# Two-layer hybrid-attention transformer trunk with adaptive normalisation and gated feed-forward

A Trainium2 kernel in Tile, and a series of changes to it. Each change is traced through the code, then its result is given.

The kernel runs two layers over 1024 tokens in two halves `X` of 512. Each layer projects a half, runs its sliding-window, `SB` and latent attention steps, projects the result out and applies a gated feed-forward block. Work is written as lists of costed steps, and `merge` interleaves two lists while keeping the order inside each. Fp32 operands are split into high and low parts, and `mm3` sums three products in PSUM tiles of tags such as `B` and `D`. SBUF tiles rotate through tags such as `g4`, `g2`, `whl` and `wraw`, and operands pass between stages through DRAM tiles of pool `dr`; Tile orders each reader after the writes that the code traced before it.

## The inputs

The reference program's inputs, by name, type and shape:

~~~text
x: float32 [1, 1024, 1024]
c: float32 [1, 1024]
positions: int32 [1, 1024]
rel_table: float32 [32, 6]
norm1_g: float32 [2, 1024]
norm2_g: float32 [2, 1024]
w_ada: float32 [2, 1024, 6144]
b_ada: float32 [2, 6144]
w_in: float32 [2, 1024, 1824]
mla_cq_g: float32 [2, 256]
w_uq: float32 [2, 256, 576]
mla_ckv_g: float32 [2, 128]
w_ukv: float32 [2, 128, 768]
mla_qn_g: float32 [2, 96]
mla_kn_g: float32 [2, 96]
sw_qn_g: float32 [2, 64]
sw_kn_g: float32 [2, 64]
sw_sinks: float32 [2, 6]
w_out: float32 [2, 1024, 1024]
w_up: float32 [2, 1024, 5632]
conv_w: float32 [2, 3, 5632]
conv_b: float32 [2, 5632]
w_down: float32 [2, 2816, 1024]
~~~

## The kernel

This version passes the check below. Parts that the changes do not touch are left out, as marked.

~~~python
import math
from contextlib import ExitStack
import numpy as np
import concourse.bass as bass
import concourse.tile as tile
from concourse import bass_utils, mybir
from concourse.masks import make_identity
from concourse._compat import with_exitstack
F32 = mybir.dt.float32
F32R = mybir.dt.float32r
BF16 = mybir.dt.bfloat16
I32 = mybir.dt.int32
AF = mybir.ActivationFunctionType
ALU = mybir.AluOpType
AX = mybir.AxisListType
PSUM = bass.MemoryType.PSUM
DRAM = bass.MemoryType.DRAM
P = 128
S = 1024
D = 1024
NB = S // P
KB = D // P
DEPTH = 2
NF = 22
EPS = 1e-6
NEG = -1e30
G4 = 25
G2 = 11
W5 = 4
WHL = 8
WRAW = 3
HP = 60
LA_M = 3
LA_SB = 1
LA_SW = 2
KA = 4
KN = 1
KS = 25
WSW = 2.0
WSB = 2.2
UPD = 1
C_N1, C_N2, C_BADA, C_CW, C_CB = 0, 8, 16, 64, 196
C_CQG, C_CKVG, C_QN, C_KN, C_SQ, C_SK = 240, 242, 243, 244, 245, 246
NCOL = 247
R_QR, R_KR, R_SINK = 0, 32, 64
NROW = 70
@with_exitstack
def hybrid_trunk(ctx, tc, x, cT, pos, rel, w_ada, w_sbqk, w_g3, w_g1, w_g2, w_uq, w_ukv,
                 w_out, w_up, w_down, cols, rows, onehot, invf, out, dbg=None):
    nc = tc.nc
    dbg = dbg or {}
    const = ctx.enter_context(tc.tile_pool(name="const", bufs=1))
    sml = ctx.enter_context(tc.tile_pool(name="sml", bufs=2))
    big = ctx.enter_context(tc.tile_pool(name="big", bufs=G4))
    wp = ctx.enter_context(tc.tile_pool(name="wp", bufs=WHL))
    ps = ctx.enter_context(tc.tile_pool(name="ps", bufs=2, space=PSUM))
    dr = ctx.enter_context(tc.tile_pool(name="dr", bufs=1, space=DRAM))
    act, dve, pool, pe = nc.scalar, nc.vector, nc.gpsimd, nc.tensor
    def g4(shape, dt=F32, name="g"):
        return big.tile(shape, dt, tag="g4", name=name)
    def g2(shape, dt=F32, name="h"):
        return big.tile(shape, dt, tag="g2", bufs=G2, name=name)
    def w5(shape, dt=F32, name="w"):
        return big.tile(shape, dt, tag="w5", bufs=W5, name=name)
    def psA(name="pa"):
        return ps.tile([P, S], F32, tag="A", bufs=1, name=name)
    def psB(name="pb"):
        return ps.tile([P, 512], F32, tag="B", bufs=3, name=name)
    def psD(name="pd"):
        return ps.tile([P, 512], F32, tag="D", bufs=3, name=name)
    def mm(o, lh, rh, start, stop):
        pe.matmul(o, lh, rh, start=start, stop=stop)
    def mm3(o, lh, rh, first, last):
        mm(o, lh[0], rh[0], first, False)
        mm(o, lh[0], rh[1], False, False)
        mm(o, lh[1], rh[0], False, last)
    def f(ap):
        return ap.bitcast(F32)
    ident = const.tile([P, P], F32, name="ident")
    make_identity(nc, ident)
    identb = const.tile([P, P], BF16, name="identb")
    dve.tensor_copy(identb[:], ident[:])
    ones = const.tile([P, P], F32, name="ones")
    dve.memset(ones[:], 1.0)
    one1 = const.tile([P, 1], F32, name="one1")
# ... lines 86 to 88 left out
    for n, (step, base, cm) in enumerate(((-1, -1, 1), (-1, 0, 1), (1, 0, -1))):
        dve.memset(maskf[:], 0.0)
        pool.affine_select(out=maskf[:], in_=maskf[:], pattern=[[step, P]],
                           compare_op=ALU.is_ge, fill=NEG, base=base, channel_multiplier=cm)
        mb = const.tile([P, P], BF16, name=f"mask{n}")
        dve.tensor_copy(mb[:], maskf[:])
# ... lines 95 to 97 left out
    for l in range(DEPTH):
        ct = const.tile([P, NCOL], F32, name=f"col{l}")
        nc.sync.dma_start(ct[:], cols[l])
        colt.append(ct)
        rt = const.tile([P, NROW], F32, name=f"row{l}")
        nc.sync.dma_start(rt[:], rows[l:l + 1, :].to_broadcast([P, NROW]))
        rowt.append(rt)
    posi = const.tile([P, NB], I32, name="posi")
    nc.sync.dma_start(posi[:], pos)
    ivf = const.tile([P, 16], F32, name="ivf")
    nc.sync.dma_start(ivf[:], invf)
    sil = const.tile([P, KB], F32, name="sil")
# ... lines 110 to 116 left out
    posf = const.tile([P, NB], F32, name="posf")
    dve.tensor_copy(posf[:], posi[:])
    cosT = const.tile([P, NB, 16], F32, name="cosT")
    sinT = const.tile([P, NB, 16], F32, name="sinT")
# ... lines 121 to 124 left out
    TWO_PI = 2 * math.pi
# ... lines 126 to 128 left out
    MAGIC = 1.5 * 2 ** 23
# ... lines 130 to 140 left out
    tz = dr.tile([6, P, 384], F32, name="tz")
    def dtile(shape, dt, name):
        return dr.tile(shape, dt, name=name)
    x0 = dtile([KB, P, S], F32, "x0")
    x1 = [dtile([KB, P, 512], F32, f"x1_{X}") for X in range(2)]
    LX = [(l, X) for l in range(DEPTH) for X in range(2)]
# ... lines 147 to 154 left out
    def dma(o, i):
        o, i = (t.bitcast(F32) if t.dtype == F32R else t for t in (o, i))
        nc.sync.dma_start(o, i)
    def rsqrt(v, n):
        y = sml.tile([P, n], F32, tag=f"ry{n}", bufs=2, name="ry")
        t = sml.tile([P, n], F32, tag=f"rt{n}", bufs=2, name="rt")
        dve.tensor_scalar(y[:].bitcast(I32), v.bitcast(I32), -0.5, float(0x5F3759DF), op0=ALU.mult, op1=ALU.add)
        for it in range(3):
            dve.scalar_tensor_tensor(t[:], y[:], -0.5, y[:], op0=ALU.mult, op1=ALU.mult)
            dve.tensor_tensor(t[:], t[:], v, op=ALU.mult)
            dve.scalar_tensor_tensor(v if it == 2 else y[:], t[:], 1.5, y[:], op0=ALU.add, op1=ALU.mult)
    def after(ins, prev):
        for p in prev:
            tc.add_manual_dep(ins.ins, p.ins.name, mybir.DependencyInfo(
                mybir.DependencyClass.NoSync, mybir.DependencyReason.DATA), reason="act table order")
    def split_raw(raw, shape, name, lo_eng=None, new=None, prev=()):
        new = new or (lambda n: wp.tile(shape, F32R, tag="whl", name=n))
        hi, lo = new(f"{name}_h"), new(f"{name}_l")
        after(act.copy(hi[:], raw[:]), prev)
        (lo_eng or pool).tensor_tensor(lo[:], raw[:], f(hi[:]), op=ALU.subtract)
        return hi, lo
    def split_w(dram_ap, shape, name, lo_eng=None, new=None):
        raw = wp.tile(shape, F32, tag="wraw", bufs=WRAW, name=f"{name}_r")
        dma(raw[:], dram_ap)
        return split_raw(raw, shape, name, lo_eng, new)
    def junk():
        return sml.tile([P, 256], BF16, tag="junk", bufs=1, name="junk")
    def step(cost, fn, *args):
        return (cost, lambda: fn(*args))
    def run(steps):
        for _, fn in steps:
            fn()
    def merge(main, fill):
        tm, tf = sum(c for c, _ in main), sum(c for c, _ in fill)
        out, i, am, af = [], 0, 0.0, 0.0
        for s in main:
            out.append(s)
            am += s[0]
            while i < len(fill) and af * tm <= tf * am:
                af += fill[i][0]
                out.append(fill[i])
                i += 1
        return out + fill[i:]
    def pipeline(units, stages):
        out = []
        for t in range(len(units) + max(lag for _, lag, _ in stages)):
            for fn, lag, c in stages:
                if 0 <= t - lag < len(units):
                    out.append(step(c, fn, *units[t - lag]))
        return out
    def spread(base, fill, i0, i1):
        i0, i1 = max(i0, 0), max(i1, 0)
        return base[:i0] + [x for i in range(i0, i1 + 1) for x in
                            [s for n, s in enumerate(fill) if i0 + n * (i1 - i0) // max(len(fill), 1) == i] + base[i:i + 1]] + base[i1 + 1:]
    mods = [const.tile([P, 48], F32, name=f"mods{l}") for l in range(DEPTH)]
    amod = [const.tile([P, 16], F32, name=f"amod{l}") for l in range(DEPTH)]
    ada_acc = {}
    def ada_load(l, g, k, own):
        raw = (g4([P, 1024], name=f"ada{l}_{g}_{k}") if own else
               wp.tile([P, 1024], F32, tag="whl", name=f"ada{l}_{g}_{k}") if own is False else
               wp.tile([P, 1024], F32, tag="wraw", bufs=WRAW, name=f"ada{l}_{g}_{k}"))
        dma(raw[:], w_ada[l, k * P:(k + 1) * P, g * 1024:(g + 1) * 1024])
        return raw
    def ada_step(l, g, k, own=None, raw=None):
        raw = raw or ada_load(l, g, k, own)
        if k == 0:
            acc = ada_acc[g] = g4([P, 1024], name=f"adac{l}_{g}")
            dve.tensor_scalar(acc[:], raw[:], sil[:, 0:1], None, op0=ALU.mult)
        else:
            acc = ada_acc[g]
            dve.scalar_tensor_tensor(acc[:], raw[:], sil[:, k:k + 1], acc[:],
                                     op0=ALU.mult, op1=ALU.add)
        if k == KB - 1:
            for hf in range(2):
                q = psB(f"adat{l}_{g}_{hf}")
                for j in range(4):
                    jj = hf * 4 + j
                    pe.transpose(q[:, j * P:(j + 1) * P], acc[:, jj * P:(jj + 1) * P], ident[:])
                c0 = g * 8 + hf * 4
                m = mods[l][:, c0:c0 + 4]
                dve.tensor_reduce(m, q[:].rearrange("p (a b) -> p a b", b=P), axis=AX.X, op=ALU.add)
                dve.tensor_tensor(m, m, colt[l][:, C_BADA + c0:C_BADA + c0 + 4], op=ALU.add)
                if g in (1, 4):
                    o = (0 if g == 1 else 8) + hf * 4
                    gcol = (C_N1 if g == 1 else C_N2) + hf * 4
                    dve.scalar_tensor_tensor(amod[l][:, o:o + 4], m, 1.0, colt[l][:, gcol:gcol + 4],
                                             op0=ALU.add, op1=ALU.mult)
    def ada_steps(l, gs):
        return [(0.1, lambda g=g, k=k: ada_step(l, g, k)) for g in gs for k in range(KB)]
    xt, hs = {}, {}
    def xsl(X, k):
        return xt[X][k // 2][:, k % 2, :]
    def norm_steps(l, which, X):
        st = {}
        def sums():
            acc = g2([P, 512], name=f"nacc{l}{which}{X}")
            act.activation(acc[:], xsl(X, 0), AF.Square)
            for k in range(1, KB):
                sq = g2([P, 512], name=f"nsq{k}")
                act.activation(sq[:], xsl(X, k), AF.Square)
                dve.tensor_tensor(acc[:], acc[:], sq[:], op=ALU.add)
            q = psB(f"nms{l}{which}{X}")
            for b in range(4):
                mm(q[:, b:b + 1], acc[:, b * P:(b + 1) * P], ones[:, 0:1], True, True)
            v = sml.tile([P, 4], F32, tag="nv", name="nv")
            dve.tensor_scalar(v[:], q[:, 0:4], 1.0 / D, EPS, op0=ALU.mult, op1=ALU.add)
            rsqrt(v[:], 4)
            t = g2([P, 4, P], name="nt")
            dve.tensor_tensor(t[:], ident[:].unsqueeze(1).to_broadcast([P, 4, P]),
                              v[:].unsqueeze(2).to_broadcast([P, 4, P]), op=ALU.mult)
            r = st["r"] = psB(f"nr{l}{which}{X}")
            mm(r[:], ones[:], t[:].rearrange("p a b -> p (a b)"), True, True)
            hs[l, which, X] = ([], [])
        def pair(kp):
            hi = g4([P, 2, 512], F32R, name=f"hh{X}_{kp}")
            lo = g4([P, 2, 512], F32R, name=f"hl{X}_{kp}")
            for j in range(2):
                k = kp * 2 + j
                o = (0 if which == 1 else 8) + k
                a = amod[l][:, o:o + 1]
                o = (0 if which == 1 else 24) + k
                b = mods[l][:, o:o + 1]
                xr = g2([P, 512], name="nxr")
                dve.tensor_tensor(xr[:], xsl(X, k), st["r"][:], op=ALU.mult)
                act.activation(hi[:, j, :], xr[:], AF.Identity, scale=a, bias=b)
                if j:
                    act.activation(xr[:], xr[:], AF.Identity, scale=a, bias=b)
                else:
                    dve.tensor_scalar(xr[:], xr[:], a, b, op0=ALU.mult, op1=ALU.add)
                (dve if j else pool).tensor_tensor(lo[:, j, :], xr[:], f(hi[:, j, :]), op=ALU.subtract)
            hs[l, which, X][0].append(hi)
            hs[l, which, X][1].append(lo)
        return [(1.0, sums)] + [step(0.0, pair, kp) for kp in range(4)]
    def hslice(h, k, c0=0, n=512):
        return (h[0][k // 2][:, k % 2, c0:c0 + n], h[1][k // 2][:, k % 2, c0:c0 + n])
    def combine(o, n, targets, name):
        row0 = targets[0][0]
        oth = 64 - row0
        tmp = sml.tile([P, 384], F32, tag="otmp", name=f"otmp_{name}")
        act.copy(tmp[row0:row0 + 64, :n], o[oth:oth + 64, :n])
        for (_, ap, c, cn) in targets:
            dve.tensor_tensor(ap, o[row0:row0 + 64, c:c + cn], tmp[row0:row0 + 64, c:c + cn], op=ALU.add)
    def mix_out(l, X, fb, src):
        t = g4([P, 2, 512], F32R, name=f"mixo{fb}")
        act.copy(t[:, 0, :], src)
        pool.tensor_tensor(t[:, 1, :], src, f(t[:, 0, :]), op=ALU.subtract)
        dma(d_mix[l, X, fb][:], t[:])
    ropet = {}
    def proj(l, X):
        col, row = colt[l], rowt[l]
        st = {}
        def h():
            return hs[l, 1, X]
        def tm_block(key, wdram, n, b, evac):
            if b == 0:
                if l == 0 and X == 0 and key == "wg1":
                    st[key] = w1_first
                else:
                    st[key] = [split_w(wdram[l, kp * 256:(kp + 1) * 256, :].rearrange("(k p) n -> p k n", p=P),
                                       [P, 2, n], f"{key}{kp}", lo_eng=dve if kp % 2 else pool) for kp in range(4)]
            q = psD(f"{key}_{b}")
            for k in range(KB):
                w = st[key][k // 2]
                mm3(q[:, :n], hslice(h(), k, b * P, P), (w[0][:, k % 2, :], w[1][:, k % 2, :]), k == 0, k == KB - 1)
            evac(b, q)
        def ev1(b, q):
            if b == 0:
                st["ssl"] = sml.tile([P, 3, 4], F32, tag="ssl", name="ssl")
                st["g1"] = []
            if b % 2 == 0:
                st["g1"].append(g4([P, 2, 416], name=f"g1_{b}"))
            t = st["g1"][b // 2]
            dve.tensor_copy(t[:, b % 2, :], q[:, :416])
            j = junk()
            for s, (c0, c1) in enumerate(((0, 256), (256, 384), (384, 416))):
                act.activation(j[:, :c1 - c0], q[:, c0:c1], AF.Square, accum_out=st["ssl"][:, s, b:b + 1])
        def ev2(b, q):
            if b == 0:
                st["ssw"] = sml.tile([P, 8, 4], F32, tag="ssw", name="ssw")
                st["g2"] = []
            if b % 2 == 0:
                st["g2"].append(g4([P, 2, 512], name=f"g2_{b}"))
            t = st["g2"][b // 2]
            act.copy(t[:, b % 2, :], q[:])
            sq = g2([P, 512], name="g2sq")
            act.activation(sq[:], q[:], AF.Square)
            dve.tensor_reduce(st["ssw"][:, :, b], sq[:].rearrange("p (h d) -> p h d", d=64), axis=AX.X, op=ALU.add)
        def sb_block(m):
            wh, wl = split_w(w_sbqk[l, m], [P, KB, P], f"wsb{m}", lo_eng=dve if m % 2 else pool)
            q = psD(f"sbp{m}")
            for k in range(KB):
                mm3(q[:], (wh[:, k, :], wl[:, k, :]), hslice(h(), k), k == 0, k == KB - 1)
            t = g4([P, 2, 512], F32R, name=f"sbst{m}")
            sc = 0.125 if m < 2 else 1.0
            act.activation(t[:, 0, :], q[:], AF.Copy, scale=sc)
            dve.scalar_tensor_tensor(t[:, 1, :], q[:], sc, f(t[:, 0, :]), op0=ALU.mult, op1=ALU.subtract)
            for r in range(2):
                dma(d_sb[l, X, m][r].rearrange("(a p) n -> p a n", p=64), t[r * 64:r * 64 + 64, :, :])
        def ev3(b, q):
            if b % 2 == 0:
                st["vb"] = g4([P, 2, 4, P], F32R, name=f"vsb{b}")
# ... lines 356 to 365 left out
        def sw_rstd():
            v = st["ssw"][:]
            dve.tensor_scalar(v, v, 1.0 / 64, EPS, op0=ALU.mult, op1=ALU.add)
            rsqrt(v.rearrange("p a b -> p (a b)"), 32)
            dve.tensor_scalar(v[:, 0:6, :], v[:, 0:6, :], 0.125, None, op0=ALU.mult)
            for b in range(4):
                qk = st["g2"][b // 2][:, b % 2, :].rearrange("p (g d) -> p g d", d=64)
                (pool if b % 2 else dve).tensor_tensor(
                    qk, qk, v[:, :, b].unsqueeze(2).to_broadcast([P, 8, 64]), op=ALU.mult)
# ... lines 375 to 384 left out
        def rope_tables():
            t4 = const.tile([P, 4, NB, 32], F32, tag="ropetab", bufs=1, name="ropetab")
# ... lines 387 to 398 left out
        def rope_key():
# ... lines 400 to 402 left out
            kr2 = sml.tile([P, 2, 4, 32], F32, tag="kr2", bufs=1, name="kr2")
# ... lines 404 to 413 left out
        def lat_rstd():
            v = st["ssl"]
            dve.tensor_scalar(v[:, 0, :], v[:, 0, :], 1.0 / 256, EPS, op0=ALU.mult, op1=ALU.add)
            dve.tensor_scalar(v[:, 1, :], v[:, 1, :], 1.0 / 128, EPS, op0=ALU.mult, op1=ALU.add)
            rsqrt(v[:, 0:2, :].rearrange("p a b -> p (a b)"), 8)
        def lat_scale(b):
            t = st["g1"][b // 2]
            dve.tensor_scalar(t[:, b % 2, 0:256], t[:, b % 2, 0:256], st["ssl"][:, 0, b:b + 1], None, op0=ALU.mult)
            dve.tensor_scalar(t[:, b % 2, 256:384], t[:, b % 2, 256:384], st["ssl"][:, 1, b:b + 1], None, op0=ALU.mult)
        def lat_transpose(fb):
            t = st["lat", fb] = g4([P, 2, 512], F32R, name=f"lat{fb}")
            gc = col[:, C_CQG + fb:C_CQG + fb + 1]
            q = psB(f"latt{fb}")
            for b in range(4):
                pe.transpose(q[:, b * P:(b + 1) * P], st["g1"][b // 2][:, b % 2, fb * P:(fb + 1) * P], ident[:])
            act.activation(t[:, 0, :], q[:], AF.Copy, scale=gc)
            dve.scalar_tensor_tensor(t[:, 1, :], q[:], gc, f(t[:, 0, :]), op0=ALU.mult, op1=ALU.subtract)
        def lat_w(g):
            def whole(shape):
                t = g4([P, 2] + shape, F32R, name="wlat")
                parts = iter((t[:, 0], t[:, 1]))
                return lambda n: next(parts)
            st["wq", g] = [split_w(w_uq[l, k * P:(k + 1) * P, g * 288:(g + 1) * 288], [P, 288], f"wuq{k}",
                                   new=whole([288])) for k in range(2)]
            st["wkv", g] = split_w(w_ukv[l, :, g * 384:(g + 1) * 384], [P, 384], "wukv", new=whole([384]))
        def up_proj(g, b):
            if b == 0:
                st["ssm", g] = sml.tile([P, 4, 6], F32, tag="ssm", name="ssm")
# ... lines 442 to 446 left out
            ssm = st["ssm", g]
            bs = slice(b * P, (b + 1) * P)
            la = [st["lat", fb] for fb in range(3)]
            q = psB(f"mq{b}_{g}")
            for k in range(2):
                mm3(q[:, :288], (la[k][:, 0, bs], la[k][:, 1, bs]), st["wq", g][k], k == 0, k == 1)
            q3 = q[:, :288].rearrange("p (h d) -> p h d", d=96)
            qd = st["q", g][:, b]
            act.copy(qd, q3)
            sq = sml.tile([P, 3, 96], F32, tag="pf", bufs=2, name="msq")
            pool.tensor_tensor(sq[:], qd, qd, op=ALU.mult)
            dve.tensor_reduce(ssm[:, b, 0:3], sq[:], axis=AX.X, op=ALU.add)
            kv = psB(f"mkv{b}_{g}")
            mm3(kv[:, :384], (la[2][:, 0, bs], la[2][:, 1, bs]), st["wkv", g], True, True)
            kv3 = kv[:, :384].rearrange("p (h d) -> p h d", d=P)
            kd = st["k", g][:, b, :, 0:64]
            act.copy(kd, kv3[:, :, 0:64])
            sq = sml.tile([P, 3, 64], F32, tag="pf", bufs=2, name="msk")
# ... lines 465 to 471 left out
        def qk_apply(g):
# ... lines 473 to 479 left out
            R = v[:, :, 3:6]
# ... lines 481 to 484 left out
            R = v[:, :, 0:3]
            dve.tensor_tensor(q[:], q[:], R.unsqueeze(3).to_broadcast([P, 4, 3, 96]), op=ALU.mult)
            tmp = sml.tile([P, 4, 3, 32], F32, tag="pf", bufs=2, name="qrt")
# ... lines 488 to 494 left out
        def ml_operand(hd, qk):
# ... lines 496 to 499 left out
            for b in range(4):
                pe.transpose(q[0:nr, b * P:(b + 1) * P], src[:, b, r, 0:nr], ident[:])
            act.activation(t[0:nr, 0, :], q[0:nr, :], AF.Copy, scale=col[0:nr, gcol:gcol + 1])
            dve.scalar_tensor_tensor(t[0:96, 1, :], q[0:96, :], col[0:96, gcol:gcol + 1], f(t[0:96, 0, :]),
                                     op0=ALU.mult, op1=ALU.subtract)
            d = dst[l, X, hd]
            dma(d[0, 0:nr, :], t[0:nr, 0, :])
            dma(d[1, 0:96, :], t[0:96, 1, :])
        c1, c2, c3, cs = 4.2, 5.1, 3.9, 5.1
        G1 = [step(c1, tm_block, "wg1", w_g1, 416, b, ev1) for b in range(4)]
        G2 = [step(c2, tm_block, "wg2", w_g2, 512, b, ev2) for b in range(4)]
        SB = [step(cs, sb_block, m) for m in range(4)]
        G3 = [step(c3, tm_block, "wg3", w_g3, 384, b, ev3) for b in range(4)]
        lat = [step(0, lat_rstd), step(0, rope_key), step(0, lat_w, 0)]
        lat += [step(0, lat_scale, b) for b in range(4)]
        lat += [step(0.7, lat_transpose, fb) for fb in range(3)]
        ups = [[step(1.3, up_proj, g, b) for b in range(4)] + [step(0, qk_apply, g)] for g in range(2)]
        ops = [[step(0.8, ml_operand, 3 * g + r, qk) for r in range(3) for qk in range(2)] for g in range(2)]
        sw = [step(0, sw_rstd)] + [step(0.7, sw_operand, r) for r in range(4)]
        return G1, G2, G3 + SB, sw, lat + ups[0] + [step(0, lat_w, 1)], ops[0] + ups[1] + ops[1]
    def mixers(l, X):
        col, row = colt[l], rowt[l]
        LK = 512 * (X + 1)
        keyt = g4 if X else g2
        mix = {}
        sw = {}
        def sw_load(g):
            q = sw["q", g] = []
            for r in range(3):
                t = g2([P, 512], F32R, name=f"swq{r}{g}")
                dma(t[:], d_sw[l, X, r][g])
                q.append(t)
            k2 = sw["k", g] = g4([P, 640], F32R, name=f"swk{g}")
            kl = sw["kl", g] = g4([64, 640], F32R, name=f"swkl{g}")
            v = sw["v", g] = g4([P, 5, P], F32R, name=f"swv{g}")
            src = [(1, X, slice(P, 640), slice(0, 512))]
            if X:
                src.append((0, 0, slice(0, P), slice(384, 512)))
            for n, Y, ds, ss in src:
# ... lines 539 to 541 left out
                dma(v[:, 1:5] if n else v[:, 0:1], (d_vsw[l, Y][:] if n else d_vsw[l, Y][:, 3:4])[:, :, g, :])
            t = sw["b", g] = g4([P, 3, 256], name=f"bias{g}")
            for r in range(3):
                base = tz[g * 3 + r]
                dma(t[:, r, :], bass.AP(base.tensor, base.offset + 127, [[383, P], [1, 256]]))
            if g == 0:
                for r in range(3):
                    mix[5 + r] = g2([P, 512], name=f"mix{5 + r}")
                ns = sw["ns"] = sml.tile([P, 6], F32, tag="nsink", name="nsink")
                dve.tensor_scalar(ns[:], row[:, R_SINK:R_SINK + 6], -1.0, None, op0=ALU.mult)
        def sw_front(n, g):
            head = X == 0 and n == 0
            k0 = P if head else n * P
            W, bo = (P, P) if head else (256, 0)
            st = psA(f"sw{n}_{g}")
            s = sw["s", n, g] = g4([P, 3, 256], name=f"sws{n}_{g}")
            s3 = st[:, :768].rearrange("p (r k) -> p r k", k=256)
            ks = slice(k0, k0 + 256)
            for r in range(3):
                q_ = sw["q", g][r][:, n * P:(n + 1) * P]
                mm(s3[:, r, :], q_, sw["k", g][:, ks], r != 1, False)
                mm(s3[:, r, :], q_[0:64], sw["kl", g][0:64, ks], False, r != 0)
            sk = row[:, R_SINK + 3 * g:R_SINK + 3 * g + 3]
            m = sml.tile([P, 3], F32, tag="swm", bufs=4, name="swm")
            e = sml.tile([P, 3], F32, tag="swe", bufs=4, name="swe")
            sm = sml.tile([P, 3], F32, tag="sws", bufs=4, name="swsum")
            with tc.high_priority(HP):
                dve.tensor_tensor(s[:, :, :W], s3[:, :, :W], sw["b", g][:, :, bo:bo + W], op=ALU.add)
                dve.tensor_reduce(m[:], s[:, :, :W], axis=AX.X, op=ALU.max, negate=True)
                dve.tensor_tensor(m[:], m[:], sw["ns"][:, 3 * g:3 * g + 3], op=ALU.min)
                for r in range(3):
                    act.activation(s[:, r, :W], s[:, r, :W], AF.Exp, bias=m[:, r:r + 1],
# ... lines 574 to 579 left out
        def sw_mid(n, g):
            s = sw.pop(("s", n, g))
            sw["p", n, g] = []
            for kx in range(1 if X == 0 and n == 0 else 2):
                tp = psB(f"swp{n}_{g}_{kx}")
                for r in range(3):
# ... lines 586 to 603 left out
        SW = pipeline([(n, g) for g in range(2) for n in range(4)],
                      [(sw_front, 0, 0.7), (sw_mid, LA_SW, 0.5), (sw_back, LA_SW + 1, 0.6)])
        SW0 = [step(0, sw_load, 0)]
        SW = SW[:5] + [step(0, sw_load, 1)] + SW[5:]
# ... lines 608 to 623 left out
        def sb_front(hd, u):
            q2, k2, kl, _ = sbo[hd]
            pr = []
            for i in (2 * u, 2 * u + 1):
                L = (i + 1) * P
# ... lines 629 to 692 left out
        SB = [step(1.0 + X, sb_front, *units[i]) for i in range(LA_SB)]
# ... lines 694 to 704 left out
        SW = SW[:-4] + [step(0, sb_load, 0)] + SW[-4:]
# ... lines 706 to 720 left out
        def row_max(hd, i):
            q, kh, _, _ = mlo[hd]
            if i == 0:
                mxs[hd] = sml.tile([P, 2, 4], F32, tag="mx", name="mx")
            L = (4 * X + i + 1) * P
# ... lines 726 to 735 left out
        def max_row(hd):
            mx = mxs[hd]
            if X:
                dve.tensor_tensor(mx[:, 0], mx[:, 0], mx[:, 1], op=ALU.max)
            q = psB(f"mr{hd}")
            for i in range(4):
                pe.transpose(q[0:1, i * P:(i + 1) * P], mx[:, 0, i:i + 1], ident[:])
            act.activation(mlo[hd][0][96:97, 0, :], q[0:1, :], AF.Copy, scale=-1.0)
        def head_front(hd):
            return ([step(0.3 + 0.25 * X, row_max, hd, i) for i in range(4)] +
                    [step(0.2, max_row, hd)])
        def pv_front(hd, j):
# ... lines 748 to 759 left out
            pf = sml.tile([P, 512], F32, tag="pf", bufs=2, name="pf")
            pt = mpt[hd, j] = g4([P, 2, 512], F32R, name="mpt")
            with tc.high_priority(HP):
                act.activation(pf[:, v0:], sp[:, v0:], AF.Exp)
            if j % 2:
# ... lines 765 to 769 left out
        def pv_back(hd, j):
# ... lines 771 to 776 left out
            for i in range(max(j - 4 * X, 0), 4):
                for part in range(2):
                    mm(o[:, i * 256:(i + 1) * 256], pt[:, part, i * P:(i + 1) * P], vv,
                       j == 0 and part == 0 and i % 2 == 0,
                       j == 4 * X + i and part == 1 and i % 2 == 1)
        def pv_out(hd):
            if hd % 2 == 0:
# ... lines 784 to 786 left out
            rs = sml.tile([P, 4], F32, tag="rs4", bufs=2, name="rs4")
            dve.reciprocal(rs[:], o4[:, :, 128])
            tmp = sml.tile([P, 4, 64], F32, tag="otmp", name="otm")
# ... lines 790 to 806 left out
        allseq = [(hd, j) for hd in range(6) for j in range(nj)]
        fronts = [step(0.5, pv_front, *e) for e in allseq]
        pv = []
        for n, e in enumerate(allseq):
            if n + LA_M < len(allseq):
                pv.append(fronts[n + LA_M])
            pv.append(step(0.8, pv_back, *e))
            if e[1] == nj - 1:
                pv.append(step(0.3, pv_out, e[0]))
        per = 2 * nj + 1
        for hd in range(5, 0, -1):
            i1 = hd * per - 2 * LA_M - 3
            pv = spread(pv, head_front(hd), i1 - 8, i1)
            pv = spread(pv, [step(0, ml_load, hd)], i1 - 12, i1 - 12)
        SB = SB[:-6] + [step(0, ml_load, 0)] + SB[-6:]
        return (SW0, [(c * WSW, fn) for c, fn in SW], [(c * WSB, fn) for c, fn in SB],
                head_front(0) + fronts[:LA_M] + pv)
    last_mix = {}
    def out_proj(l, X):
        st = {"w": {}, "mix": {}}
        gate1 = mods[l][:, 16:24]
        def load():
            xt[X] = []
            for kp in range(4):
                t = g4([P, 2, 512], name=f"x_{l}_{X}_{kp}")
                src = x0[2 * kp:2 * kp + 2, :, X * 512:X * 512 + 512] if l == 0 else x1[X][2 * kp:2 * kp + 2]
                dma(t[:], src.rearrange("k p n -> p k n"))
                xt[X].append(t)
        def weights(m):
            if m < KB:
                st["w"][m] = split_w(w_out[l, m], [P, KB, P], f"wo{m}", lo_eng=dve if m % 2 else pool)
        order = (5, 6, 7, 0, 1, 2, 3, 4)
        def load_mix():
            st["mix"][4] = last_mix[X]
            for fb in order[:-1]:
                t = st["mix"][fb] = g4([P, 2, 512], F32R, name=f"mixi{fb}")
                dma(t[:], d_mix[l, X, fb][:])
        def block(m):
            weights(m + 1)
            wh, wl = st["w"].pop(m)
            q = psD(f"wo{m}")
            for n, k in enumerate(order):
                t = st["mix"][k]
                mm3(q[:], (wh[:, k, :], wl[:, k, :]), (t[:, 0, :], t[:, 1, :]), n == 0, n == KB - 1)
            dve.scalar_tensor_tensor(xsl(X, m), q[:], gate1[:, m:m + 1], xsl(X, m), op0=ALU.mult, op1=ALU.add)
        return [step(0, load), step(0, weights, 0)], [step(0, load_mix)] + [step(5.1, block, m) for m in range(KB)]
    def ffn(l):
        col = colt[l]
        gate2 = mods[l][:, 40:48]
        ups_all, done, wts = [], [], {}
        def up_w(n):
            if n < len(ups_all):
                (fi, X), gv = ups_all[n]
                key = fi, gv, n if n and ups_all[n - 1] != ((fi, 1 - X), gv) else n - 1
                if key not in wts:
                    wts[key] = split_w(w_up[l, gv * NF + fi], [P, KB, P], f"wu{fi}_{gv}",
                                       lo_eng=dve if gv and UPD else pool)
                return wts[key]
        def up(n, cv):
            wh, wl = up_w(n)
            up_w(n + 1)
            e, gv = ups_all[n]
            fi, X = e
            mb = gv * NF + fi
            h = hs[l, 2, X]
            q = psD(f"up{fi}_{gv}")
            for k in range(KB):
                mm3(q[:], (wh[:, k, :], wl[:, k, :]), hslice(h, k), k == 0, k == KB - 1)
            c = cv[e, gv] = g2([P, 512], name=f"cv{fi}_{gv}")
            cw = [col[:, C_CW + j * 44 + mb:C_CW + j * 44 + mb + 1] for j in range(3)]
            act.activation(c[:], q[:], AF.Identity, scale=cw[2], bias=col[:, C_CB + mb:C_CB + mb + 1])
            dve.scalar_tensor_tensor(c[:, 1:], q[:, :511], cw[1], c[:, 1:], op0=ALU.mult, op1=ALU.add)
            dve.scalar_tensor_tensor(c[:, 2:], q[:, :510], cw[0], c[:, 2:], op0=ALU.mult, op1=ALU.add)
            if X == 0:
                dve.tensor_copy(ubound[:, mb, :], q[:, 510:512])
            else:
                dve.scalar_tensor_tensor(c[:, 0:2], ubound[:, mb, :], cw[0], c[:, 0:2], op0=ALU.mult, op1=ALU.add)
                dve.scalar_tensor_tensor(c[:, 0:1], ubound[:, mb, 1:2], cw[1], c[:, 0:1], op0=ALU.mult, op1=ALU.add)
        def glu(g, cv, ents, joint):
            for e in g:
                act.activation(cv[e, 0][:], cv[e, 0][:], AF.Silu)
            if joint:
                pair = [w5([P, 2, 512], F32R, name=f"a{g[0][0]}") for _ in range(2)]
            for n, e in enumerate(g):
                v = cv[e, 1]
                dve.tensor_tensor(v[:], cv[e, 0][:], v[:], op=ALU.mult)
# ... lines 893 to 897 left out
        def down_w(g, wd):
            for fi, _ in g:
                if fi not in wd:
                    wd[fi] = split_w(w_down[l, fi * P:(fi + 1) * P, :], [P, D], f"wd{fi}")
        def down(g, ents, wd, X, m):
            use = [e for e in g if e[1] == X]
            ms = slice(m * P, (m + 1) * P)
            q = psD(f"dn{X}_{m}")
            for n, e in enumerate(use):
                wh, wl = wd[e[0]]
                ah, al = ents[e]
                mm3(q[:], (wh[:, ms], wl[:, ms]), (ah, al), n == 0, n == len(use) - 1)
            dve.scalar_tensor_tensor(xsl(X, m), q[:], gate2[:, m:m + 1], xsl(X, m), op0=ALU.mult, op1=ALU.add)
        def downs(g, ents):
            wd = {}
            Xs = sorted({e[1] for e in g})
            c = 1.3
            return [step(0, down_w, g, wd)] + [step(c, down, g, ents, wd, X, m) for X in Xs for m in range(KB)]
        pend = []
        def group(g):
            joint = len(g) == 4
            n0 = len(ups_all)
            cv, ents = {}, {}
            if joint:
                ups_all.extend((e, gv) for h2 in (g[:2], g[2:]) for gv in range(2) for e in h2)
            else:
                ups_all.extend((e, gv) for e in g for gv in range(2))
            ups = [step(5.1, up, n0 + i, cv) for i in range(2 * len(g))]
            if joint:
                ups.insert(4, step(0, glu, g[:2], cv, ents, True))
                ups.append(step(0, glu, g[2:], cv, ents, True))
            else:
                ups.append(step(0, glu, g, cv, ents, False))
            prev = pend.pop() if pend else []
            pend.append(downs(g, ents))
            return ups[:1] + prev[:1] + ups[1:2] + prev[1:] + ups[2:]
        def flush():
            return pend.pop()
        return group, flush, up_w
    def emit_out(X, b):
        t = g4([P, D], name=f"outt{b}")
        for kh in range(2):
            q = psD(f"outp{b}_{kh}")
            for k in range(4):
                pe.transpose(q[:, k * P:(k + 1) * P], xsl(X, kh * 4 + k)[:, b * P:(b + 1) * P], ident[:])
            (dve.tensor_copy if kh else act.copy)(t[:, kh * 512:kh * 512 + 512], q[:])
        bb = X * 4 + b
        dma(out[bb * P:(bb + 1) * P, :], t[:])
    def spill(X):
        for kp in range(4):
            dma(x1[X][2 * kp:2 * kp + 2].rearrange("k p n -> p k n"), xt[X][kp][:])
    ubound = const.tile([P, 44, 2], F32, name="ubound")
    def bias_tables():
        relt = g2([33, 6], name="relt")
        dve.memset(relt[32:33, :], 1.0)
# ... lines 953 to 957 left out
        for h in range(6):
            q = psB(f"tzp{h}")
            mm(q[:, :384], rep[:, h, :], oht[:], True, True)
            t = g2([P, 384], name="tz")
            act.copy(t[:], q[:, :384])
            dma(tz[h], t[:])
    def first_weights():
        raws = []
        for kp in range(4):
            raw = wp.tile([P, 2, 416], F32, tag="wraw", bufs=WRAW, name=f"wg1{kp}_r") if kp < WRAW else g4([P, 2, 416], name="wg1_r")
            dma(raw[:], w_g1[0, kp * 256:(kp + 1) * 256, :].rearrange("(k p) n -> p k n", p=P))
            raws.append(raw)
        return raws
    w1_raw = first_weights()
    first = [(g, k, ada_load(0, g, k, k >= 4)) for k in range(KB) for g in (0, 1)]
    sqj = g4([P, D], BF16, name="xsq")
    xss = sml.tile([P, NB], F32, tag="xss", bufs=1, name="xss")
    for b in range(NB):
        if b < 4:
            t = w5([P, KB, P], name="xT0")
            t = [t[:, 0:4], t[:, 4:8]]
        else:
            t = [g2([P, 4, P], name="xT0")[:] for _ in range(2)]
        act.activation(sqj[:], xin[b][:], AF.Square, accum_out=xss[:, b:b + 1])
        for kh in range(2):
            q = psD(f"xtp{b}_{kh}")
            for k in range(4):
                kk_ = kh * 4 + k
                pe.transpose(q[:, k * P:(k + 1) * P], xin[b][:, kk_ * P:(kk_ + 1) * P], ident[:])
            spl = act.copy(t[kh], q[:].rearrange("p (k n) -> p k n", n=P))
            dma(x0[kh * 4:kh * 4 + 4, :, b * P:(b + 1) * P].rearrange("k p n -> p k n"), t[kh])
    with tc.high_priority(HP):
        dve.tensor_scalar(xss[:], xss[:], 1.0 / D, EPS, op0=ALU.mult, op1=ALU.add)
        rsqrt(xss[:], NB)
    for b in range(NB):
        act.mul(xin[b][:], xin[b][:], xss[:, b:b + 1])
    for e in first[:8]:
        ada_step(0, *e[:2], raw=e[2])
    w1_first = [split_raw(raw, [P, 2, 416], f"wg1{kp}", pool, prev=[spl]) for kp, raw in enumerate(w1_raw)]
    for e in first[8:]:
        ada_step(0, *e[:2], raw=e[2])
    def first_half(X):
        hs[0, 1, X] = his, los = [], []
        def pair(kp):
            hi = g4([P, 2, 512], F32R, name=f"hh{X}_{kp}")
            lo = g4([P, 2, 512], F32R, name=f"hl{X}_{kp}")
            for j in range(2):
                k = kp * 2 + j
                q = psB(f"xn{k}_{X}")
                for b in range(4):
                    pe.transpose(q[:, b * P:(b + 1) * P], xin[X * 4 + b][:, k * P:(k + 1) * P], ident[:])
                a, b_ = amod[0][:, k:k + 1], mods[0][:, k:k + 1]
                xr = g2([P, 512], name="nxr")
                act.activation(hi[:, j, :], q[:], AF.Identity, scale=a, bias=b_)
                if j:
                    act.activation(xr[:], q[:], AF.Identity, scale=a, bias=b_)
                else:
                    dve.tensor_scalar(xr[:], q[:], a, b_, op0=ALU.mult, op1=ALU.add)
                (dve if j else pool).tensor_tensor(lo[:, j, :], xr[:], f(hi[:, j, :]), op=ALU.subtract)
            his.append(hi)
            los.append(lo)
        return [step(1.5, pair, kp) for kp in range(4)]
    NP_ = KA + KN
    for l in range(DEPTH):
        if l == 0:
            run(first_half(0))
            n1B = first_half(1)
            ada = ada_steps(0, range(2, 6))
        else:
            n1B = norm_steps(l, 1, 1)
            ada = []
        pA, pB = proj(l, 0), proj(l, 1)
        mA, mB = mixers(l, 0), mixers(l, 1)
        oA, oB = out_proj(l, 0), out_proj(l, 1)
        group, flush, up_w = ffn(l)
        fA = [s for p in range(NP_) for s in group([(2 * p, 0), (2 * p + 1, 0)])]
        fJ = [s for fi in range(2 * NP_, NF, 2) for s in group([(fi + i, X) for i in range(2) for X in range(2)])]
        fB = [s for p in range(NP_) for s in group([(2 * p, 1), (2 * p + 1, 1)])]
        tail = flush()
        main = pA[0] + ([step(0, bias_tables)] if l == 0 else []) + merge(pA[1] + pA[2], pA[4])
        run(merge(main, ada[:12]))
        run(merge(pA[3] + mA[0] + pA[5], n1B))
        main = pB[0] + pB[1] + merge(pB[2][:4], pB[3]) + pB[2][4:]
        att = merge(mA[1] + mA[2] + mA[3], ada[12:])
        run(merge(main[:-2], att) + oA[0] + mB[0] + main[-2:])
        run(merge(oA[1], merge(pB[4], mB[1][:KS])))
        with tc.high_priority(HP):
            run(norm_steps(l, 2, 0))
        nw = len(fA) * KA // NP_
        run(merge(fA[:nw - 3], merge(pB[5], mB[1][KS:]) + mB[2] + mB[3]) + oB[0] + fA[nw - 3:nw])
        run(oB[1])
        run(merge(fA[nw:], norm_steps(l, 2, 1)))
        run(merge(fJ, ada_steps(1, range(6)) if l == 0 else []))
        run(fB[:19])
        if l + 1 < DEPTH:
            spill(0)
            run(merge(fB[19:] + tail, norm_steps(l + 1, 1, 0)))
            spill(1)
        else:
            run(merge(fB[19:] + tail, [step(1.2, emit_out, 0, b) for b in range(4)]))
            for b in range(4):
                emit_out(1, b)
# ... lines 1060 to 1062 left out
def _layout(inp):
    A = lambda n: np.asarray(inp[n])
    o = {}
    o["x"] = A("x")[0]
    o["cT"] = A("c")[0].reshape(KB, P).T
    o["pos"] = A("positions")[0].reshape(NB, P).T
    o["rel"] = A("rel_table")
# ... lines 1070 to 1073 left out
    def mblocks(w):
        l, k, n = w.shape
        return w.reshape(l, k // P, P, n // P, P).transpose(0, 3, 2, 1, 4)
    o["w_sbqk"] = mblocks(np.concatenate([part[0], part[1]], 2))
    o["w_g3"] = np.concatenate([part[2], part[8]], 2)
    o["w_g1"] = np.concatenate([part[3], part[4], part[5]], 2)
    swq = part[6].reshape(DEPTH, D, 2, 3, 64).transpose(0, 1, 3, 2, 4).reshape(DEPTH, D, 384)
    o["w_g2"] = np.concatenate([swq, part[7]], 2)
    o["w_uq"] = A("w_uq")
    o["w_ukv"] = A("w_ukv")
    wo = A("w_out")
    wsw = wo[:, 640:].reshape(DEPTH, 2, 3, 64, D).transpose(0, 2, 1, 3, 4).reshape(DEPTH, 384, D)
    o["w_out"] = mblocks(np.concatenate([wo[:, :640], wsw], 1))
    o["w_up"] = mblocks(A("w_up"))
    o["w_down"] = A("w_down")
    cb = lambda v: v.reshape(DEPTH, -1, P).transpose(0, 2, 1)
# ... lines 1090 to 1111 left out
    o["invf"] = np.tile(np.power(np.float32(10000.0), -np.arange(16, dtype=np.float32) / np.float32(16))[None], (P, 1))
    return {k: np.ascontiguousarray(v) for k, v in o.items()}
_ORDER = ["x", "cT", "pos", "rel", "w_ada", "w_sbqk", "w_g3", "w_g1", "w_g2", "w_uq", "w_ukv",
          "w_out", "w_up", "w_down", "cols", "rows", "onehot", "invf"]
def kernel(**inputs):
    import concourse.bacc as bacc
# ... lines 1118 to 1120 left out
    for n in _ORDER:
        a = lay[n]
        arrays[f"in_{n}_dram"] = a
        args.append(nc.dram_tensor(f"in_{n}_dram", a.shape, mybir.dt.from_np(a.dtype), kind="ExternalInput").ap())
    o = nc.dram_tensor("out_0_dram", (S, D), F32, kind="ExternalOutput").ap()
# ... lines 1126 to 1130 left out
~~~

## The check

Each version is built for the chip and then run in the instruction-level simulator with its race detector on. The run must end, and the outputs must be finite and agree with the reference within bounds. A version can fail by a data race (a PSUM bank conflict among them), a semaphore race, a deadlock, NaN or inf, wrong values, a read of memory that it has not written, or a refusal by the build. The simulator fills memory that was never written with NaN and refuses most reads of bytes that still belong to an earlier tile. Tile gives a tile its slot at its first write; tiles of one tag take their slots in the order in which the code first writes them, while other ready work may be reordered; a deadlock over slots is found when the kernel is built.

## Change 1, to the kernel above

~~~diff
--- before.py
+++ after.py
@@ -35,10 +35,6 @@
 LA_SW = 2
 KA = 4
 KN = 1
-KS = 25
-WSW = 2.0
-WSB = 2.2
-UPD = 1
 C_N1, C_N2, C_BADA, C_CW, C_CB = 0, 8, 16, 64, 196
 C_CQG, C_CKVG, C_QN, C_KN, C_SQ, C_SK = 240, 242, 243, 244, 245, 246
 NCOL = 247
@@ -819,8 +815,7 @@
             pv = spread(pv, head_front(hd), i1 - 8, i1)
             pv = spread(pv, [step(0, ml_load, hd)], i1 - 12, i1 - 12)
         SB = SB[:-6] + [step(0, ml_load, 0)] + SB[-6:]
-        return (SW0, [(c * WSW, fn) for c, fn in SW], [(c * WSB, fn) for c, fn in SB],
-                head_front(0) + fronts[:LA_M] + pv)
+        return SW0, SW, SB, head_front(0) + fronts[:LA_M] + pv
     last_mix = {}
     def out_proj(l, X):
         st = {"w": {}, "mix": {}}
@@ -859,8 +854,7 @@
                 (fi, X), gv = ups_all[n]
                 key = fi, gv, n if n and ups_all[n - 1] != ((fi, 1 - X), gv) else n - 1
                 if key not in wts:
-                    wts[key] = split_w(w_up[l, gv * NF + fi], [P, KB, P], f"wu{fi}_{gv}",
-                                       lo_eng=dve if gv and UPD else pool)
+                    wts[key] = split_w(w_up[l, gv * NF + fi], [P, KB, P], f"wu{fi}_{gv}")
                 return wts[key]
         def up(n, cv):
             wh, wl = up_w(n)
@@ -1037,14 +1031,13 @@
         main = pA[0] + ([step(0, bias_tables)] if l == 0 else []) + merge(pA[1] + pA[2], pA[4])
         run(merge(main, ada[:12]))
         run(merge(pA[3] + mA[0] + pA[5], n1B))
-        main = pB[0] + pB[1] + merge(pB[2][:4], pB[3]) + pB[2][4:]
+        main = pB[0] + pB[1] + merge(pB[2], pB[3])
         att = merge(mA[1] + mA[2] + mA[3], ada[12:])
         run(merge(main[:-2], att) + oA[0] + mB[0] + main[-2:])
-        run(merge(oA[1], merge(pB[4], mB[1][:KS])))
-        with tc.high_priority(HP):
-            run(norm_steps(l, 2, 0))
+        run(merge(oA[1], pB[4]))
+        run(merge(norm_steps(l, 2, 0), merge(pB[5], mB[1])))
         nw = len(fA) * KA // NP_
-        run(merge(fA[:nw - 3], merge(pB[5], mB[1][KS:]) + mB[2] + mB[3]) + oB[0] + fA[nw - 3:nw])
+        run(merge(fA[:nw - 3], mB[2] + mB[3]) + oB[0] + fA[nw - 3:nw])
         run(oB[1])
         run(merge(fA[nw:], norm_steps(l, 2, 1)))
         run(merge(fJ, ada_steps(1, range(6)) if l == 0 else []))
~~~

The change drops the `WSW`, `WSB`, `KS` and `UPD` tuning, merges all of `pB[2]` with `pB[3]`, and runs `norm_steps(l, 2, 0)` merged with `pB[5]` and `mB[1]`. Two things are to be checked: whether every `d_sw` write by `sw_operand` precedes the `sw_load` in `mB[0]` that reads it, and whether the `psB` buffers suffice while `st["r"]` is held from `sums` to the last `pair`.

`w_g2` joins 384 query columns and 128 key columns, so `sw_operand` with `r` = 3 makes the keys. `sw_load` takes its queries from `r` 0 to 2 and also fills the key tiles `k2` and `kl`. In `merge(pB[2], pB[3])`, `tm` is 4·3.9 + 4·5.1 = 36 and `tf` is 2.8. The fourth operand needs 2.1·36 = 75.6: after six main steps 2.8·25.8 = 72.24 falls short, after seven 2.8·30.9 = 86.52 suffices.

So `main` ends in `sb_block(2)`, `sw_operand(3)`, `sb_block(3)`, and `main[-2:]` holds the last two. The line `oA[0] + mB[0] + main[-2:]` traces the key load before the key write, so Tile has no earlier write to make it wait for.

In the norm, the `pair` steps cost 0, so the whole fill lands between `sums` and the first `pair`. `st["r"]` keeps one of three `B` buffers; two remain for `up_proj`'s `q` and `kv`, or `sw_mid`'s two `tp`. The fault is the key load: in layer 0 it reads DRAM never written, which is NaN.

Verdict: it produces NaN or inf.

Result: the version produced NaN or inf.

~~~text
NonfiniteError: dsw013_184 has 32768 nan elements, 100%
~~~

## Change 2, to the kernel above

~~~diff
--- before.py
+++ after.py
@@ -35,7 +35,8 @@
 LA_SW = 2
 KA = 4
 KN = 1
-KS = 25
+KS = 6
+NSB = 6
 WSW = 2.0
 WSB = 2.2
 UPD = 1
@@ -305,18 +306,21 @@
         st = {}
         def h():
             return hs[l, 1, X]
-        def tm_block(key, wdram, n, b, evac):
-            if b == 0:
-                if l == 0 and X == 0 and key == "wg1":
+        def tm_pair(key, wdram, n, bp, evac):
+            if bp == 0:
+                if l == 0 and X == 0 and key == "wg2":
                     st[key] = w1_first
                 else:
                     st[key] = [split_w(wdram[l, kp * 256:(kp + 1) * 256, :].rearrange("(k p) n -> p k n", p=P),
                                        [P, 2, n], f"{key}{kp}", lo_eng=dve if kp % 2 else pool) for kp in range(4)]
-            q = psD(f"{key}_{b}")
+            bs = (2 * bp, 2 * bp + 1)
+            q = [psD(f"{key}_{b}") for b in bs]
             for k in range(KB):
                 w = st[key][k // 2]
-                mm3(q[:, :n], hslice(h(), k, b * P, P), (w[0][:, k % 2, :], w[1][:, k % 2, :]), k == 0, k == KB - 1)
-            evac(b, q)
+                for i, b in enumerate(bs):
+                    mm3(q[i][:, :n], hslice(h(), k, b * P, P), (w[0][:, k % 2, :], w[1][:, k % 2, :]), k == 0, k == KB - 1)
+            for i, b in enumerate(bs):
+                evac(b, q[i])
         def ev1(b, q):
             if b == 0:
                 st["ssl"] = sml.tile([P, 3, 4], F32, tag="ssl", name="ssl")
@@ -506,17 +510,17 @@
             dma(d[0, 0:nr, :], t[0:nr, 0, :])
             dma(d[1, 0:96, :], t[0:96, 1, :])
         c1, c2, c3, cs = 4.2, 5.1, 3.9, 5.1
-        G1 = [step(c1, tm_block, "wg1", w_g1, 416, b, ev1) for b in range(4)]
-        G2 = [step(c2, tm_block, "wg2", w_g2, 512, b, ev2) for b in range(4)]
+        G1 = [step(2 * c1, tm_pair, "wg1", w_g1, 416, b, ev1) for b in range(2)]
+        G2 = [step(2 * c2, tm_pair, "wg2", w_g2, 512, b, ev2) for b in range(2)]
         SB = [step(cs, sb_block, m) for m in range(4)]
-        G3 = [step(c3, tm_block, "wg3", w_g3, 384, b, ev3) for b in range(4)]
+        G3 = [step(2 * c3, tm_pair, "wg3", w_g3, 384, b, ev3) for b in range(2)]
         lat = [step(0, lat_rstd), step(0, rope_key), step(0, lat_w, 0)]
         lat += [step(0, lat_scale, b) for b in range(4)]
         lat += [step(0.7, lat_transpose, fb) for fb in range(3)]
         ups = [[step(1.3, up_proj, g, b) for b in range(4)] + [step(0, qk_apply, g)] for g in range(2)]
         ops = [[step(0.8, ml_operand, 3 * g + r, qk) for r in range(3) for qk in range(2)] for g in range(2)]
         sw = [step(0, sw_rstd)] + [step(0.7, sw_operand, r) for r in range(4)]
-        return G1, G2, G3 + SB, sw, lat + ups[0] + [step(0, lat_w, 1)], ops[0] + ups[1] + ops[1]
+        return G1, G2, G3, SB, sw, lat + ups[0] + [step(0, lat_w, 1)] + ops[0] + ups[1] + ops[1]
     def mixers(l, X):
         col, row = colt[l], rowt[l]
         LK = 512 * (X + 1)
@@ -964,8 +968,8 @@
     def first_weights():
         raws = []
         for kp in range(4):
-            raw = wp.tile([P, 2, 416], F32, tag="wraw", bufs=WRAW, name=f"wg1{kp}_r") if kp < WRAW else g4([P, 2, 416], name="wg1_r")
-            dma(raw[:], w_g1[0, kp * 256:(kp + 1) * 256, :].rearrange("(k p) n -> p k n", p=P))
+            raw = wp.tile([P, 2, 512], F32, tag="wraw", bufs=WRAW, name=f"wg2{kp}_r") if kp < WRAW else g4([P, 2, 512], name="wg2_r")
+            dma(raw[:], w_g2[0, kp * 256:(kp + 1) * 256, :].rearrange("(k p) n -> p k n", p=P))
             raws.append(raw)
         return raws
     w1_raw = first_weights()
@@ -993,7 +997,7 @@
         act.mul(xin[b][:], xin[b][:], xss[:, b:b + 1])
     for e in first[:8]:
         ada_step(0, *e[:2], raw=e[2])
-    w1_first = [split_raw(raw, [P, 2, 416], f"wg1{kp}", pool, prev=[spl]) for kp, raw in enumerate(w1_raw)]
+    w1_first = [split_raw(raw, [P, 2, 512], f"wg2{kp}", pool, prev=[spl]) for kp, raw in enumerate(w1_raw)]
     for e in first[8:]:
         ada_step(0, *e[:2], raw=e[2])
     def first_half(X):
@@ -1034,17 +1038,22 @@
         fJ = [s for fi in range(2 * NP_, NF, 2) for s in group([(fi + i, X) for i in range(2) for X in range(2)])]
         fB = [s for p in range(NP_) for s in group([(2 * p, 1), (2 * p + 1, 1)])]
         tail = flush()
-        main = pA[0] + ([step(0, bias_tables)] if l == 0 else []) + merge(pA[1] + pA[2], pA[4])
-        run(merge(main, ada[:12]))
-        run(merge(pA[3] + mA[0] + pA[5], n1B))
-        main = pB[0] + pB[1] + merge(pB[2][:4], pB[3]) + pB[2][4:]
-        att = merge(mA[1] + mA[2] + mA[3], ada[12:])
-        run(merge(main[:-2], att) + oA[0] + mB[0] + main[-2:])
-        run(merge(oA[1], merge(pB[4], mB[1][:KS])))
+        pG1, pG2, pG3, pSB, swp, prep = pA
+        SW0, SW, SB, ML = mA
+        run(merge(pG2 + ([step(0, bias_tables)] if l == 0 else []) + pG3, ada[:6]))
+        run(merge(pSB + pG1, swp + SW0 + SW))
+        run(merge(SB[:NSB], n1B))
+        fill = merge(SB[NSB:] + prep + ML, ada[6:])
+        pG1, pG2, pG3, pSB, swp, prep = pB
+        SW0, SW, SB, ML = mB
+        main = pG2 + merge(pG3, swp) + pG1 + pSB
+        run(merge(main[:-2], fill) + oA[0] + SW0 + main[-2:])
+        run(merge(oA[1][:-1], prep))
         with tc.high_priority(HP):
-            run(norm_steps(l, 2, 0))
+            run(oA[1][-1:] + norm_steps(l, 2, 0))
         nw = len(fA) * KA // NP_
-        run(merge(fA[:nw - 3], merge(pB[5], mB[1][KS:]) + mB[2] + mB[3]) + oB[0] + fA[nw - 3:nw])
+        run(SW[:KS])
+        run(merge(fA[:nw - 3], SW[KS:] + SB + ML) + oB[0] + fA[nw - 3:nw])
         run(oB[1])
         run(merge(fA[nw:], norm_steps(l, 2, 1)))
         run(merge(fJ, ada_steps(1, range(6)) if l == 0 else []))
~~~

The change computes projection blocks in pairs through `tm_pair`, loads `wg2` first, and reorders the projection, attention and normalisation steps of both halves. Two things are to be checked: whether two open `psD` accumulators per `tm_pair` fit the three buffers of tag `D`, and whether the first half's `ml_operand` writes for head 0 come before the `ml_load` of head 0 placed inside `SB`.

`tm_pair` opens two `psD` tiles, and tag `D` has `bufs=3`. Both are drained by `evac` after the last `k`, and neither `ev1` nor `ev2` opens another `D` tile. The next step's first tile takes the third buffer and its second takes the one that `evac(b, q[i])` returns for `i` = 0. Two open accumulators fit.

`SB = SB[:-6] + [step(0, ml_load, 0)] + SB[-6:]` keeps the head 0 load inside `SB`. What head 0 needs is made in `prep`: `up_proj(0, b)` computes `kv`, 128 columns per head of which `kd` takes `0:64` and the rest are values, and `ml_operand(0, qk)` in `ops[0]` writes queries and keys.

For the first half the code runs `merge(SB[:NSB], n1B)`, then builds `merge(SB[NSB:] + prep + ML, ada[6:])`. `merge` keeps its main list in order. Whichever side of index 6 the load falls on, it stands before the first step of `prep`. Tile follows traced order, so the load has no earlier write to wait for. In layer 0 the head's value buffer was never written, and the load brings in NaN.

Verdict: it produces NaN or inf.

Result: the version produced NaN or inf.

~~~text
NonfiniteError: dmv000_249 has 65536 nan elements, 100%
~~~

## Change 3, to the kernel above

~~~diff
--- before.py
+++ after.py
@@ -516,7 +516,7 @@
         ups = [[step(1.3, up_proj, g, b) for b in range(4)] + [step(0, qk_apply, g)] for g in range(2)]
         ops = [[step(0.8, ml_operand, 3 * g + r, qk) for r in range(3) for qk in range(2)] for g in range(2)]
         sw = [step(0, sw_rstd)] + [step(0.7, sw_operand, r) for r in range(4)]
-        return G1, G2, G3 + SB, sw, lat + ups[0] + [step(0, lat_w, 1)], ops[0] + ups[1] + ops[1]
+        return G1, G2, SB + G3, sw, lat + ups[0] + [step(0, lat_w, 1)], ops[0] + ups[1] + ops[1]
     def mixers(l, X):
         col, row = colt[l], rowt[l]
         LK = 512 * (X + 1)
~~~

The change makes `proj` return the `sb_block` steps ahead of the `wg3` blocks, so the last two steps of `main` become `wg3` blocks. Two things are to be checked: whether the `whl` slots held by the `wg3` weights can be released for `weights(0)` of `oA[0]`, and whether `ev3` has written all of `d_vsw[l, 1]` before the `sw_load` in `mB[0]` reads it.

`tm_block` splits the `wg3` weights at `b` = 0 into four pairs of high and low tiles, which fill all `WHL = 8` slots of `whl` until block 3 has used them. `weights(0)` in `oA[0]` wants two more and stands before blocks 2 and 3 in the code. Those two blocks write no new `whl` tile; their matmuls need only `psD` buffers and the tiles already loaded. They can go ahead while `weights(0)` waits, so the eight slots come back and no circle forms.

`w_g3` joins `part[2]` and `part[8]`, and each `wg3` block is evacuated by `ev3`, which feeds `d_vsw`. `pB[2][4:]` is now `G3`, so `main[-2:]` is blocks 2 and 3. The line `oA[0] + mB[0] + main[-2:]` traces `sw_load(0)` ahead of both.

That load moves `d_vsw[l, Y][:]` with `Y` = 1 into `v[:, 1:5]`, all four token blocks. Blocks 2 and 3 have not even been computed at that point in the code, and Tile orders a read only after writes traced earlier. In layer 0 the load therefore reads unwritten DRAM, which holds NaN.

Verdict: it produces NaN or inf.

Result: the version produced NaN or inf.

~~~text
NonfiniteError: dvsw01_198 has 65536 nan elements, 100%
~~~
